# A change to a kernel

A Trainium2 kernel in Tile. Each change is traced through the code before it is run; then its result is given, and at the end why.

## The inputs

From the reference program:

~~~python
D_MODEL = 1024
BATCH = 1
SEQ = 1024
DEPTH = 1
N_MIXERS = 4
QBLOCK = 128
NORM_EPS = 1e-6
NEG_BIG = -1e30
F32 = jnp.float32
DA_HEADS = 8
DA_HEAD_DIM = 64
DA_IN_WIDTH = 3 * DA_HEADS * 2 * DA_HEAD_DIM
NSA_HEADS = 16
NSA_KV_GROUPS = 2
NSA_HEAD_DIM = 64
NSA_QBLOCK = 64
CMP_BLOCK = 32
CMP_STRIDE = 16
CMP_HIDDEN = 256
SEL_BLOCK = 64
N_SELECT = 8
WINDOW = 512
NSA_IN_WIDTH = NSA_HEADS * NSA_HEAD_DIM + 6 * NSA_KV_GROUPS * NSA_HEAD_DIM + 3 * NSA_HEADS
GDN_HEADS = 8
GDN_HEAD_DIM = 128
GDN_CHUNK = 64
GDN_IN_WIDTH = 4 * GDN_HEADS * GDN_HEAD_DIM + 2 * GDN_HEADS
CONV_WIDTH = 4
LRU_WIDTH = D_MODEL
LRU_BLOCKS = 4
LRU_C = 8.0
N_GROUPS = 4
EXPERTS_PER_GROUP = 4
N_EXPERTS = N_GROUPS * EXPERTS_PER_GROUP
TOP_K_IN_GROUP = 2
D_EXPERT = 512
kernel_name = 'hybrid_interleaved_diffattn_nsa_gdn_rglru_hmoe'
~~~

The reference program's inputs, by name, type and shape:

~~~text
x: float32 [1, 1024, 1024]
norm_mix: float32 [1, 1024]
norm_ffn: float32 [1, 1024]
da_w_in: float32 [1, 1024, 3072]
da_q_norm: float32 [1, 64]
da_k_norm: float32 [1, 64]
da_lambda_q1: float32 [1, 64]
da_lambda_k1: float32 [1, 64]
da_lambda_q2: float32 [1, 64]
da_lambda_k2: float32 [1, 64]
da_subln: float32 [1, 128]
da_w_out: float32 [1, 1024, 1024]
nsa_w_in: float32 [0, 1024, 1840]
nsa_q_norm: float32 [0, 64]
nsa_k_norm: float32 [0, 3, 64]
nsa_cmp_pos: float32 [0, 2, 32, 64]
nsa_cmp_w1: float32 [0, 2, 2048, 256]
nsa_cmp_w2: float32 [0, 2, 256, 64]
nsa_w_out: float32 [0, 1024, 1024]
gdn_w_in: float32 [0, 1024, 4112]
gdn_conv_w: float32 [0, 4, 3072]
gdn_a_log: float32 [0, 8]
gdn_dt_bias: float32 [0, 8]
gdn_out_norm: float32 [0, 128]
gdn_w_out: float32 [0, 1024, 1024]
lru_w_in: float32 [0, 1024, 2048]
lru_conv_w: float32 [0, 4, 1024]
lru_conv_b: float32 [0, 1024]
lru_w_a: float32 [0, 4, 256, 256]
lru_b_a: float32 [0, 1024]
lru_w_x: float32 [0, 4, 256, 256]
lru_b_x: float32 [0, 1024]
lru_lambda: float32 [0, 1024]
lru_w_out: float32 [0, 1024, 1024]
moe_w_group: float32 [1, 1024, 4]
moe_b_group: float32 [1, 4]
moe_w_router: float32 [1, 1024, 16]
moe_b_router: float32 [1, 16]
moe_w_gate: float32 [1, 16, 1024, 512]
moe_w_up: float32 [1, 16, 1024, 512]
moe_w_down: float32 [1, 16, 512, 1024]
~~~

## The kernel

This version passes the check below. Parts that the changes do not touch are left out, as marked.

~~~python
from contextlib import ExitStack
import concourse.bass as bass
import concourse.tile as tile
from concourse import mybir
from concourse._compat import with_exitstack
F32 = mybir.dt.float32
F32R = mybir.dt.float32r
BF = mybir.dt.bfloat16
I32 = mybir.dt.int32
AF = mybir.ActivationFunctionType
OP = mybir.AluOpType
AX = mybir.AxisListType
PSUM = bass.MemoryType.PSUM
DRAM = bass.MemoryType.DRAM
T = 1024
D = 1024
H = 8
NT = T // 128
NK = D // 128
LAMBDA_INIT = 0.2
EPS = 1e-6
NE = 16
FE = 512
CAP = 140
REM = CAP - 128
XW = D + NE
RSQRT_MAGIC = 0x5F3759DF
@with_exitstack
def trunk_layer_kernel(ctx, tc, a, out, dbg=None):
    nc = tc.nc
    vec, act, pool, pe, sp = nc.vector, nc.scalar, nc.gpsimd, nc.tensor, nc.sync
    ctx.enter_context(tc.manual_schedule())
    cst = ctx.enter_context(tc.tile_pool(name="cst", bufs=1))
    dram = ctx.enter_context(tc.tile_pool(name="dram", bufs=1, space=DRAM))
    def f(ap):
        return ap.bitcast(F32)
    uid = [0]
    def rsqrt(src, n, pl, tag, eng=None, bufs=2):
        eng = eng or pool
        t = pl.tile([128, 2, n], F32, name="rs_" + tag, bufs=bufs)
        y, u = t[:, 0], t[:, 1]
        eng.tensor_scalar(y.bitcast(I32), src.bitcast(I32), -0.5, float(RSQRT_MAGIC), op0=OP.mult, op1=OP.add)
        for _ in range(3):
            eng.tensor_mul(u, y, y)
            if eng is pool:
                eng.tensor_mul(u, u, src)
                eng.tensor_scalar(u, u, -0.5, 1.5, op0=OP.mult, op1=OP.add)
                eng.tensor_mul(y, y, u)
            else:
                eng.scalar_tensor_tensor(u, u, -0.5, src, op0=OP.mult, op1=OP.mult)
                eng.scalar_tensor_tensor(y, u, 1.5, y, op0=OP.add, op1=OP.mult)
        return y
    ident = cst.tile([128, 128], F32, name="ident")
# ... lines 54 to 56 left out
    o_dram = dram.tile([H - 2, 128, T], F32, name="o_dram")
    xn_dram = dram.tile([T, XW], F32, name="xn_dram")
    xin = a["x"].rearrange("b (t p) d -> (b t) p d", p=128)
    w_in = a["da_w_in"].rearrange("o (c p) (s h e) -> p (o c) s h e", p=128, s=3, h=H)
    big = ctx.enter_context(tc.tile_pool(name="big", bufs=8))
    wp = ctx.enter_context(tc.tile_pool(name="wp", bufs=11))
    def big_tile(shape, dt, name):
        return big.tile(shape, dt, name=name, tag="b8")
    def w_tile(shape, dt, name):
        return wp.tile(shape, dt, name=name, tag="w")
    rt = ctx.enter_context(tc.tile_pool(name="rt", bufs=1))
    wr = rt.tile([128, NK, 20], F32, name="wr")
    b20 = rt.tile([128, 20], F32, name="b20")
    gcol = rt.tile([128, NK], F32, name="gcol")
    ramp = rt.tile([128, 4], F32, name="ramp")
    before = rt.tile([128, 128], BF, name="before")
    ones = rt.tile([128, 128], BF, name="ones")
    slot1 = rt.tile([128, CAP], BF, name="slot1")
    tokp = rt.tile([128, NT, 4], BF, name="tokp")
    dump = rt.tile([128, 2], F32, name="dump")
    rmask = rt.tile([128, 4], F32, name="rmask")
    thr = rt.tile([128, 8], F32, name="thr")
    rank1 = rt.tile([128, NT, NE], F32, name="rank1")
    cnt1 = rt.tile([128, NE], F32, name="cnt1")
    ia = rt.tile([128, NE, 4], F32, name="ia")
    ir = rt.tile([128, 4, 4], F32, name="ir")
    gidx = rt.tile([128, NE + 4], I32, name="gidx")
    sidx = rt.tile([128, NE + 4], I32, name="sidx")
    nround = rt.tile([128, 1], I32, name="nround")
    def routing_constants():
# ... lines 87 to 101 left out
        pool.affine_select(before, ones, pattern=[[1, 128]], compare_op=OP.is_gt, fill=0.0,
                           base=0, channel_multiplier=-1)
        pool.memset(rmask, 1.0)
        pool.affine_select(rmask, rmask, pattern=[[-REM, 4]], compare_op=OP.is_ge, fill=0.0,
                           base=0, channel_multiplier=1)
        pool.affine_select(rmask, rmask, pattern=[[REM, 4]], compare_op=OP.is_ge, fill=0.0,
                           base=REM - 1, channel_multiplier=-1)
        pool.iota(tokp[:, :, 0], pattern=[[1, NT]], base=0, channel_multiplier=0, **imp)
        pool.iota(tokp[:, :, 1], pattern=[[0, NT]], base=0, channel_multiplier=1, **imp)
# ... lines 111 to 113 left out
    def index_masks(t):
        pm = w_tile([128, NE * CAP], BF, "pm")
        def main(e):
            vec.tensor_scalar(pm[:, e * 128:e * 128 + 128], slot1[:, :128], rank1[:, t, e:e + 1], None,
                              op0=OP.is_equal)
        def rem():
            vec.tensor_tensor(pm[:, NE * 128:].rearrange("p (b j s) -> p b j s", b=4, j=4),
                              slot1[:, None, None, 128:].to_broadcast([128, 4, 4, REM]),
                              rank1[:, t].rearrange("p (j b) -> p b j", b=4)[:, :, :, None].to_broadcast([128, 4, 4, REM]),
                              op=OP.is_equal)
        return pm, [lambda: main(order[0]), rem] + [lambda e=e: main(e) for e in order[1:]]
    def index_add(t, pm, ps_pool, tag, first, part=None):
        ps = ps_pool.tile([128, NE + 4, 4], F32, name="ix", tag=tag, bufs=1)
        lo, hi = {None: (0, NE), 0: (0, 1), 1: (1, NE)}[part]
        for e in range(lo, hi):
            pe.matmul(ps[:, e], lhsT=pm[:, e * 128:e * 128 + 128], rhs=tokp[:, t], start=True, stop=True)
        if part != 1:
            for b in range(4):
                m = NE * 128 + b * 4 * REM
                pe.matmul(ps[:4 * REM, NE + b], lhsT=pm[:, m:m + 4 * REM], rhs=tokp[:, t], start=True, stop=True)
        if first:
            vec.tensor_copy(ia, ps[:, :NE])
            vec.tensor_copy(ir[:4 * REM], ps[:4 * REM, NE:])
        else:
            vec.tensor_add(ia[:, lo:hi], ps[:, lo:hi], ia[:, lo:hi])
            if part != 1:
                vec.tensor_add(ir[:4 * REM], ps[:4 * REM, NE:], ir[:4 * REM])
    def gather_index(lo, hi):
        src, p = (ia[:, lo:hi], 128) if hi <= NE else (ir, 4 * REM)
        u = rt.tile([128, NE], F32, name="ixu", bufs=2)[:p, :hi - lo]
        vec.scalar_tensor_tensor(u, src[:p, :, 0], 128.0, src[:p, :, 1], op0=OP.mult, op1=OP.add)
        vec.tensor_copy(gidx[:p, lo:hi], u)
    def scatter_index():
        for p, lo, n, src in ((128, 0, NE, ia), (4 * REM, NE, 4, ir)):
            u = rt.tile([128, 2, NE], F32, name="ixs", bufs=2)
            tok, d = u[:p, 0, :n], u[:p, 1, :n]
            vec.scalar_tensor_tensor(tok, src[:p, :, 0], 128.0, src[:p, :, 1], op0=OP.mult, op1=OP.add)
            vec.tensor_scalar(d, src[:p, :, 2], dump[:p, 1:2], dump[:p, 0:1], op0=OP.mult, op1=OP.add)
            vec.tensor_add(sidx[:p, lo:lo + n], tok, d)
    hT = {}
    es_ps, es_att = ExitStack(), ExitStack()
    if True:
        psS = es_ps.enter_context(tc.tile_pool(name="psS", bufs=2, space=PSUM))
        psQ = es_ps.enter_context(tc.tile_pool(name="psQ", bufs=1, space=PSUM))
        att = es_att.enter_context(tc.tile_pool(name="att", bufs=1))
        bias = att.tile([128, T], F32, name="bias")
# ... lines 160 to 163 left out
        W = {}
        WC = ((0, 3), (3, 6), (6, 8))
        def load_w(h):
            for j, (c0, c1) in enumerate(WC):
                if j < 2:
                    r = w_tile([128, 3, 384], F32, "wraw")
                else:
                    r = att.tile([128, 2, 384], F32, name="wraw2")
                for c in range(c0, c1):
                    sp.dma_start(r[:, c - c0].rearrange("p (s e) -> p s e", s=3), w_in[:, c, :, h, :])
                W["r", h, j] = r
        def split_w(h, c):
            j = c // 3
            if c % 3 == 0:
                W["H", h, j] = w_tile([128, 3, 384], F32R, "wH")
                W["L", h, j] = w_tile([128, 3, 384], F32R, "wL")
            wh, wl, r = W["H", h, j][:, c % 3], W["L", h, j][:, c % 3], W["r", h, j][:, c % 3]
            g = gm[:, c:c + 1]
            act.activation(wh, r, AF.Copy, scale=g)
            vec.scalar_tensor_tensor(wl, r, g, f(wh), op0=OP.mult, op1=OP.subtract)
        xt, RX = {}, {}
        def load_x(t):
            xt[t] = w_tile([128, D], F32, "xraw")
            sp.dma_start(xt[t], xin[t])
        def norm_x(tiles, eng):
            n = len(tiles)
            ss = att.tile([128, 2], F32, name="ssx", bufs=2)[:, :n]
            for i, t in enumerate(tiles):
                sq = att.tile([128, D], F32, name="sqx", tag="pdT", bufs=2)
                act.activation(sq, xt[t], AF.Square, accum_out=ss[:, i:i + 1])
            eng.tensor_scalar(ss, ss, 1.0 / D, EPS, op0=OP.mult, op1=OP.add)
            r = rsqrt(ss, n, att, f"x{n}", eng, 8)
            for i, t in enumerate(tiles):
                RX[t] = r[:, i:i + 1]
        def transpose_x(t):
# ... lines 199 to 201 left out
            if t % 2 and t < 4:
                p8 = psS.tile([128, NK, 128], F32, name="tp8", tag="sc")
            for g in range(2):
                ps = p8[:, 4 * g:4 * g + 4] if t % 2 and t < 4 else psQ.tile([128, 4, 128], F32, name="tp", bufs=2)
# ... lines 206 to 213 left out
        gm8 = att.tile([NK, 128], F32, name="gm8")
        sp.dma_start(gm8, a["norm_mix"].rearrange("o (c p) -> (o c) p", p=128))
        gm = att.tile([128, NK], F32, name="gm")
        gq = att.tile([128, 2], F32, name="gq")
        sub08 = cst.tile([128, 1], F32, name="sub08")
        nlam = cst.tile([128, 1], F32, name="nlam")
        AH, AL, KM, VV = {}, {}, {}, {}
        QK, SS = {}, {}
        LEAD = 4
        def qkv(h, t, part):
            if part == 0:
                if h == 0 and t < LEAD and t % 2:
                    qkv.ps = psQ.tile([128, 384], F32, name="qkv", tag="po", bufs=1)
                elif (8 * h + t >= LEAD and (t - LEAD) % NT in (0, 2)):
                    qkv.ps = psS.tile([128, 384], F32, name="qkv", tag="sc")
                else:
                    qkv.ps = psQ.tile([128, 384], F32, name="qkv", tag="qkv", bufs=1)
            ps = qkv.ps
            for c in range(4 * part, 4 * part + 4):
                for x, w in ((0, "H"), (0, "L"), (1, "H")):
                    pe.matmul(ps, lhsT=hT[t][:, x, c], rhs=W[w, h, c // 3][:, c % 3],
                              start=(c == 0 and x == 0 and w == "H"), stop=(c == 7 and x == 1))
            if part == 1:
                rs = RX[t]
                if t % 2 == 0:
                    QK[h, t // 2] = att.tile([128, 2, 4, 64], F32, name="qk", bufs=2)
                    SS[h, t // 2] = att.tile([128, 2, 4], F32, name="ssq", bufs=2)
                qk = QK[h, t // 2][:, t % 2]
                act.activation(qk.rearrange("p a b -> p (a b)"), ps[:, :256], AF.Copy, scale=rs)
                v = att.tile([128, 2, 128], F32R, name="vHL", bufs=13)
                vb = att.tile([128, 128], BF, name="vb", bufs=13)
# ... lines 245 to 247 left out
                sq = att.tile([128, 4, 64], F32, name="sqk")
# ... lines 249 to 251 left out
        QN = {}
        def qk_norm(h, p):
            ss = SS.pop((h, p)).rearrange("p a b -> p (a b)")
            pool.tensor_scalar(ss, ss, 1.0 / 64, EPS, op0=OP.mult, op1=OP.add)
            rs = rsqrt(ss, 8, att, "qk").rearrange("p (a b) -> p a b", a=2)
            qk = QK.pop((h, p))
            qn = att.tile([128, 2, 4, 2, 64], F32, name="qn")
            QN[h, p] = qn
            for j in range(2):
                pool.tensor_mul(qn[:, j], qk[:, j][:, :, None, :].to_broadcast([128, 4, 2, 64]),
                                rs[:, j][:, :, None, None].to_broadcast([128, 4, 2, 64]))
        def qk_transpose(h, p):
            qn = QN.pop((h, p))
            if p == 0:
                KM[h] = att.tile([128, 2, T], F32R, name="KM")
            ahp = att.tile([128, 2, 2, 128], F32R, name="AH", bufs=2)
            alp = att.tile([128, 2, 2, 128], F32R, name="AL", bufs=2)
            both = []
            for j in range(2):
                ps = psQ.tile([128, 4, 128], F32, name="tp", bufs=2)
# ... lines 272 to 283 left out
        S, SC, PDT, OU, SM = {}, {}, {}, {}, {}
        def scores(h, t):
            w = 128 * (t + 1)
            n = 1 if w <= 512 else 2
            wc = w // n
            st = [att.tile([128, T], F32, name=f"st{c}", bufs=2 - c) for c in range(2)]
            S[h, t] = st[0]
            if h not in SM:
                SM[h] = att.tile([128, NT, 4], F32, name="sm", bufs=2)
            sm = SM[h][:, t]
            nm = att.tile([128, 2], F32, name="nm", bufs=2)
            tiles = []
            for c in range(2):
                if n == 2 or c == 0:
                    p2 = psS.tile([128, 2, 512], F32, name="sc")
                ps = p2 if n == 2 else p2[:, c:c + 1]
                tiles.append(ps)
                for k in range(n):
# ... lines 302 to 305 left out
        def biased(h, t, c):
            st, sm, nm, tiles, n, wc, w = SC[h, t]
            sv = st[c][:, :w].rearrange("p (n w) -> p n w", n=n)
            bv = bias[:, T - w:].rearrange("p (n w) -> p n w", n=n)
            vec.tensor_tensor_reduce(sv, tiles[c][:, :n, :wc], bv, -1.0, 3e38, OP.add, OP.min, nm[:, c:c + 1])
        def expo(h, t, c):
            st, sm, nm, tiles, n, wc, w = SC[h, t]
            act.activation(st[c][:, :w], st[c][:, :w], AF.Exp, scale=-1.0, bias=nm[:, c:c + 1],
                           accum_out=sm[:, c:c + 1])
        def combine(h, t):
            st, sm, nm, tiles, n, wc, w = SC.pop((h, t))
            vec.reciprocal(sm[:, 2:3], sm[:, 1:2])
            vec.scalar_tensor_tensor(sm[:, 3:4], sm[:, 0:1], nlam, sm[:, 2:3], op0=OP.mult, op1=OP.mult)
            vec.scalar_tensor_tensor(st[0][:, :w], st[1][:, :w], sm[:, 3:4], st[0][:, :w],
                                     op0=OP.mult, op1=OP.add)
        def pd_transpose(h, t):
            st = S.pop((h, t))
            ph = att.tile([128, NT, 128], F32R, name="pdH", tag="pdT", bufs=2)
            pl = att.tile([128, NT, 128], BF, name="pdL", bufs=2)
            PDT[h, t] = ph, pl
            for g in range(0, t + 1, 4):
                n = min(4, t + 1 - g)
                ps = psQ.tile([128, 4, 128], F32, name="tp", tag="po" if t < 4 else "tp", bufs=1 if t < 4 else 2)
                for k in range(n):
                    pe.transpose(ps[:, k], st[:, (g + k) * 128:(g + k + 1) * 128], ident)
                act.activation(ph[:, g:g + n], ps[:, :n], AF.Copy)
                vec.tensor_sub(pl[:, g:g + n], ps[:, :n], f(ph[:, g:g + n]))
        def pv(h, t):
            if h not in OU:
                OU[h] = {}, att.tile([128, NT], F32, name="sso", bufs=2)
            ou, sso = OU[h]
            if t % 4 == 0:
                ou[t // 4] = att.tile([128, 4, 128], F32, name="ou", bufs=3)
            ph, pl = PDT.pop((h, t))
            ps = psQ.tile([128, 2, 128], F32, name="po", bufs=1)
# ... lines 341 to 353 left out
            sq = att.tile([128, 128], F32, name="sqo")
            act.activation(sq, o, AF.Square, accum_out=sso[:, t:t + 1])
        ON = {}
        def o_norm(h):
            ou, sso = OU[h]
            sm = SM.pop(h)
            e = att.tile([128, 2, NT], F32, name="epso")
            pool.tensor_mul(e[:, 0], sm[:, :, 0], sm[:, :, 0])
            pool.tensor_scalar(e[:, 0], e[:, 0], EPS, None, op0=OP.mult)
            pool.tensor_scalar(e[:, 1], sso, 1.0 / 128, None, op0=OP.mult)
            pool.tensor_add(e[:, 0], e[:, 0], e[:, 1])
            r = rsqrt(e[:, 0], NT, att, "o")
            for g in range(2):
                pool.tensor_mul(ou[g], ou[g], r[:, 4 * g:4 * g + 4, None].to_broadcast([128, 4, 128]))
        def o_transpose(h):
            ou, sso = OU.pop(h)
            oT = att.tile([128, T], F32, name="oT")
            for g in range(2):
                ps = psQ.tile([128, 4, 128], F32, name="tp", bufs=2)
                for k in range(4):
                    pe.transpose(ps[:, k], ou[g][:, k], ident)
                act.activation(oT[:, 512 * g:512 * g + 512], ps.rearrange("p a b -> p (a b)"), AF.Copy,
                               scale=sub08)
            ON[h] = oT
            if h < H - 2:
                sp.dma_start(o_dram[h], oT)
# ... lines 380 to 382 left out
        def load_gain():
            R["gain"] = w_tile([128, D], F32, "gffn")
            g = a["norm_ffn"]
            sp.dma_start(R["gain"], bass.AP(tensor=g.tensor, offset=g.offset, ap=[[0, 128], [1, D]]))
        def load_wout(k):
            wo["r", k] = w_tile([128, 2, 512], F32, "woraw")
            c, d = 2 * (k % 4), 512 * (k // 4)
            sp.dma_start(wo["r", k], w_out[:, c:c + 2, d:d + 512])
        def split_wout(k):
            wo[k] = big_tile([128, 2, 2, 512], F32R, "wo")
            r = wo.pop(("r", k))
            act.activation(wo[k][:, 0], r, AF.Copy)
            vec.tensor_sub(wo[k][:, 1], r, f(wo[k][:, 0]))
        def load_o(t):
            ORAW[t] = att.tile([128, H - 2, 128], F32, name="oraw")
            sp.dma_start(ORAW[t], o_view[:, :H - 2, t * 128:(t + 1) * 128])
        def load_res(t):
            xr[t] = w_tile([128, D], F32, "xres")
            sp.dma_start(xr[t], xin[t])
        def prep_o(t):
            oh = w_tile([128, H, 128], F32R, "oH")
            r = ORAW.pop(t)
            ol = w_tile([128, H, 128], F32R, "oL")
            for dst, src in ((slice(0, H - 2), r), (slice(H - 2, H - 1), ON[H - 2][:, None, t * 128:(t + 1) * 128])):
                act.activation(oh[:, dst], src, AF.Copy)
                vec.tensor_sub(ol[:, dst], src, f(oh[:, dst]))
            ot[t] = oh, ol
        def o_norm1(t):
            ou, sso = OU[H - 1]
            s0 = SM[H - 1][:, t, 0:1]
            e = att.tile([128, 2], F32, name="eps1", bufs=2)
            pool.tensor_mul(e[:, 0:1], s0, s0)
            pool.tensor_scalar(e[:, 0:1], e[:, 0:1], EPS, None, op0=OP.mult)
            pool.tensor_scalar(e[:, 1:2], sso[:, t:t + 1], 1.0 / 128, None, op0=OP.mult)
            pool.tensor_add(e[:, 0:1], e[:, 0:1], e[:, 1:2])
            r = rsqrt(e[:, 0:1], 1, att, "o1")
            o = ou[t // 4][:, t % 4]
            pool.tensor_scalar(o, o, r, None, op0=OP.mult)
        def o_transpose1(t):
            ou, sso = OU[H - 1]
            oh, ol = ot[t]
            ps = psQ.tile([128, 4, 128], F32, name="tp", bufs=2)
            pe.transpose(ps[:, 0], ou[t // 4][:, t % 4], ident)
            act.activation(oh[:, H - 1], ps[:, 0], AF.Copy, scale=sub08)
            vec.scalar_tensor_tensor(ol[:, H - 1], ps[:, 0], sub08, f(oh[:, H - 1]),
                                     op0=OP.mult, op1=OP.subtract)
        def out_proj(t, half, c0=0, c1=NK):
            if c0 == 0:
                if t < 4 or half == 0:
                    out_proj.ps = psQ.tile([128, 512], F32, name="op", tag="qkv", bufs=1)
                else:
                    out_proj.ps = psS.tile([128, 512], F32, name="op", tag="sc")
            ps = out_proj.ps
            oh, ol = ot[t]
            hs = slice(512 * half, 512 * half + 512)
            for c in range(c0, c1):
                for o, w in ((oh, 0), (oh, 1), (ol, 0)):
                    pe.matmul(ps, lhsT=o[:, c], rhs=wo[4 * half + c // 2][:, w, c % 2],
                              start=(c == 0 and o is oh and w == 0), stop=(c == NK - 1 and o is ol))
            if c1 == NK:
                vec.tensor_add(xr[t][:, hs], ps, xr[t][:, hs])
        R = {}
        def square(t, half=None):
            if t not in R:
                R[t] = w_tile([128, XW], F32, "xn"), rt.tile([128, 2], F32, name="ss2", bufs=2)
            xn, ss = R[t]
            cs, k = (slice(0, D), 0) if half is None else (slice(512 * half, 512 * half + 512), half)
            junk = xn[:, cs] if half is None else R["T", t][0][:, 4:].rearrange("p a b -> p (a b)")
            act.activation(junk, xr[t][:, cs], AF.Square, accum_out=ss[:, k:k + 1])
        def residual(t):
            ot.pop(t)
            x2 = xr[t]
            sp.dma_start(out[t * 128:(t + 1) * 128], x2)
            if t == NT - 1:
                sp.dma_start(out[T:], x2)
                return
            square(t)
            xn, ss = R[t]
            pool.tensor_scalar(ss[:, 0:1], ss[:, 0:1], 1.0 / D, EPS, op0=OP.mult, op1=OP.add)
            R[t] = xn, rsqrt(ss[:, 0:1], 1, rt, "x2")
        def times_gain(t, x, q):
            pool.tensor_mul(R[t][0][:, :D].rearrange("p (c q) -> p c q", q=128)[:, :, q], x[:, :, q],
                            R["gain"].rearrange("p (q c) -> p c q", c=NK)[:, :, q])
        def route_x(t, halves=(0, 1)):
            if 0 in halves:
                if t < 5:
                    xT = att.tile([128, NK, 128], F32, name="x2T", tag="pdT", bufs=2)
                else:
                    xT = w_tile([128, NK, 128], F32, "x2T")
                R["T", t] = xT, psS.tile([128, NK, 128], F32, name="tp8", tag="sc")
            xT, ps = R["T", t]
            for k in range(4 * halves[0], 4 * halves[-1] + 4):
                pe.transpose(ps[:, k], xr[t][:, k * 128:(k + 1) * 128], ident)
            for g in halves:
                act.activation(xT[:, 4 * g:4 * g + 4], ps[:, 4 * g:4 * g + 4], AF.Copy)
        def logits(t, c0=0, c1=NK):
            if c0 == 0:
                R["l", t] = psQ.tile([128, 32], F32, name="lg", tag="tp", bufs=2)
            for c in range(c0, c1):
                pe.matmul(R["l", t][:, :20], lhsT=R["T", t][0][:, c], rhs=wr[:, c], start=(c == 0), stop=(c == NK - 1))
        fill = []
        class Interleaved:
            def __getattr__(self, name):
                def call(*args, **kw):
                    r = getattr(nc.vector, name)(*args, **kw)
                    if fill:
                        fill.pop(0)()
                    return r
                return call
        def flush():
            while fill:
                fill.pop(0)()
        def route(t):
            if t >= 0:
                logits(t)
                route_b(t)
            flush()
        iv = Interleaved()
        def first_of(eq, name):
            w = rt.tile([128, 5], F32, name=name, bufs=2)
            iv.tensor_tensor_reduce(w[:, :4], eq, ramp, 1.0, 0.0, OP.mult, OP.max, w[:, 4:5])
            iv.tensor_scalar(w[:, :4], w[:, :4], w[:, 4:5], None, op0=OP.is_equal)
            return w[:, :4]
        def route_b(t):
# ... lines 507 to 509 left out
            lg = rt.tile([128, 20], F32, name="lg", bufs=2)
            iv.scalar_tensor_tensor(lg, ps[:, :20], rs, b20, op0=OP.mult, op1=OP.add)
            if t < NT - 1:
                act.activation(xn[:, :D].rearrange("p (c q) -> p q c", q=128), x2.rearrange("p (q c) -> p q c", c=NK),
                               AF.Copy, scale=rs)
                times_gain(t, xn[:, :D].rearrange("p (c q) -> p c q", q=128), slice(0, 128))
            else:
                act.activation(xn[:, :D], xn[:, :D], AF.Copy, scale=rs)
                sp.dma_start(xn_dram[t * 128:(t + 1) * 128, :D], xn[:, :D])
            l16 = lg[:, 4:].rearrange("p (g e) -> p g e", g=4)
            s = rt.tile([128, 8], F32, name="rs", bufs=2)
            e4 = rt.tile([128, 4], F32, name="e4", bufs=2)
            eq = rt.tile([128, 4], F32, name="eq", bufs=2)
            m = rt.tile([128, 4, 4], F32, name="mx4", bufs=2)
            k = rt.tile([128, 4, 4, 4], F32, name="k16", bufs=2)
            o1, o2, l2, c = (k[:, i] for i in range(4))
            sel = rt.tile([128, 4, 4], BF, name="sel", bufs=2)
            rampb = ramp[:, None, :].to_broadcast([128, 4, 4])
            def wide(x):
                return x[:, :, None].to_broadcast([128, 4, 4])
# ... lines 530 to 543 left out
            iv.tensor_tensor_reduce(e4, og, m[:, 3], 1.0, 0.0, OP.mult, OP.add, s[:, 3:4])
            iv.tensor_reduce(m[:, 1], o2, axis=AX.X, op=OP.max)
            act.activation(s[:, 4:5], s[:, 3:4], AF.Exp)
            iv.reciprocal(s[:, 2:3], s[:, 1:2])
            iv.tensor_tensor(o2, o2, wide(m[:, 1]), op=OP.is_equal)
            iv.tensor_scalar(s[:, 5:6], s[:, 4:5], 1.0, None, op0=OP.add)
            iv.tensor_add(c, o1, o2)
            iv.reciprocal(s[:, 5:6], s[:, 5:6])
            iv.tensor_mul(sel, c, wide(og))
            iv.tensor_mul(s[:, 5:6], s[:, 5:6], s[:, 2:3])
            iv.tensor_mul(s[:, 6:7], s[:, 5:6], s[:, 4:5])
            iv.tensor_scalar(c, o1, s[:, 5:6], None, op0=OP.mult)
            iv.scalar_tensor_tensor(c, o2, s[:, 6:7], c, op0=OP.mult, op1=OP.add)
            iv.tensor_mul(xn[:, D:].rearrange("p (g e) -> p g e", g=4), c, wide(og))
            if t < NT - 1:
                sp.dma_start(xn_dram[t * 128:(t + 1) * 128], xn)
            else:
                sp.dma_start(xn_dram[t * 128:(t + 1) * 128, D:], xn[:, D:])
            R[t] = sel.rearrange("p g e -> p (g e)")
        def route_r(t):
            sv = R.pop(t)
            ps = psQ.tile([128, 32], F32, name="rk", tag="tp", bufs=2)
            pe.matmul(ps[:, :16], lhsT=before, rhs=sv, start=True, stop=True)
            pe.matmul(ps[:, 16:], lhsT=ones, rhs=sv, start=True, stop=True)
            r = rt.tile([128, NE], F32, name="rk1", bufs=2)
            vec.tensor_add(r, ps[:, :16], cnt1)
            vec.tensor_mul(rank1[:, t], r, sv)
            vec.tensor_add(cnt1, ps[:, 16:], cnt1)
            R["pm", t], todo = index_masks(t)
            fill.extend(todo)
        def route_i(t, part=None, tag="po"):
            index_add(t, R["pm", t], psQ, tag, t == 0, part)
        def load_params():
            load_params.lqk = lqk = w_tile([128, 4, 64], F32, "lqk")
            with nc.allow_non_contiguous_dma(reason="small vectors"):
                for i, n in enumerate(("da_lambda_q1", "da_lambda_k1", "da_lambda_q2", "da_lambda_k2")):
                    sp.dma_start(lqk[:, i], bass.AP(tensor=a[n].tensor, offset=a[n].offset, ap=[[0, 128], [1, 64]]))
                for i, n in enumerate(("da_q_norm", "da_k_norm")):
                    for s in range(2):
                        sp.dma_start(gq[64 * s:64 * s + 64, i:i + 1], a[n].rearrange("o d -> d o"))
                sp.dma_start(sub08, a["da_subln"].rearrange("o d -> d o"))
        def lambda_and_gains():
            ld = att.tile([128, 2], F32, name="ld")
            lqk = load_params.lqk
            lj = w_tile([128, 64], F32, "lj")
            for i in range(2):
                vec.tensor_tensor_reduce(lj, lqk[:, 2 * i], lqk[:, 2 * i + 1], 1.0, 0.0, OP.mult, OP.add, ld[:, i:i + 1])
            act.activation(ld, ld, AF.Exp)
            vec.scalar_tensor_tensor(nlam, ld[:, 1:2], -LAMBDA_INIT, ld[:, 0:1], op0=OP.add, op1=OP.subtract)
            vec.scalar_tensor_tensor(gq[:, 0:1], gq[:, 0:1], 0.125, gq[:, 1:2], op0=OP.mult, op1=OP.mult)
            vec.tensor_scalar(sub08, sub08, 1.0 - LAMBDA_INIT, None, op0=OP.mult)
        load_x(0)
        load_w(0)
        load_x(1)
        load_x(2)
        load_x(3)
        load_x(4)
        ps = psQ.tile([128, 4, 128], F32, name="tp", bufs=2)
        pe.transpose(ps[:, 0, :NK], gm8, ident[:NK, :NK])
        vec.tensor_copy(gm, ps[:, 0, :NK])
        transpose_x(0)
        for c in range(NK):
            split_w(0, c)
        norm_x([0], pool)
        def on(f_, g, *args):
            if 0 <= g < NT * H:
                f_(g // NT, g % NT, *args)
        def on1(f_, t, *args):
            if 0 <= t < NT:
                f_(t, *args)
        E0, LATE = NT * H - LEAD, 5
        def more_tokens(q):
            if q + 2 < NT:
                transpose_x(q + 2)
                for tiles in {0: [(2, 3)], 1: [(4, 5)], 3: [(6, 7)]}.get(q, ()):
                    norm_x(tiles, pool)
                if q + 5 < NT:
                    load_x(q + 5)
        def crossings(g, h, t):
            if g % 2 and 0 <= g + 1 < NT * H:
                qk_transpose((g + 1) // NT, (g + 1) % NT // 2)
            if t == (4 if h < H - 1 else 3) and 0 < h < H:
                o_transpose(h - 1)
        for g in range(-LEAD, E0 + LATE):
            h, t = divmod(g, NT)
            q = g + LEAD
            e = g - E0
            if t == 0 and 0 <= h < H:
                vec.tensor_scalar(bias, bias, 0.5, None, op0=OP.mult)
            on(scores, g)
            on(biased, g, 0)
            if g > 2:
                crossings(g, h, t)
            on(expo, g, 0)
            on(biased, g, 1)
            if e >= 0:
                on1(out_proj, e, 0)
            on(qkv, q, 0)
            on(pd_transpose, g - 1)
            on(expo, g, 1)
            on(combine, g)
            if 0 <= h < H - 1:
                if h == 0:
                    chunks = {0: (0, 1), 1: (2,), 2: (3, 4), 3: (5, 6, 7)}.get(t, ())
                else:
                    chunks = {0: (3,), 1: (4,), 2: (5,), 3: (6, 7)}.get(t, ())
                for c in chunks:
                    split_w(h + 1, c)
            if t >= 5 and 0 <= h < H - 2:
                split_w(h + 2, t - 5)
            if 0 < e + NT < NT:
                c = e + NT - 1
                split_wout(c)
                if c + 4 < NK:
                    load_wout(c + 4)
            if e == -1:
                prep_o(0)
            if e >= 0:
                on1(route_x, e - 1)
                on1(route_i, e - 3)
                on1(route_r, e - 2)
                on1(prep_o, e + 1)
                on1(o_transpose1, e + 1)
                on1(load_o, e + 2)
                on1(load_res, e + 1)
                on1(out_proj, e, 1)
                route(e - 1)
                on1(residual, e)
            if q == 0:
                transpose_x(1)
                norm_x([1], pool)
            if g <= 2:
                crossings(g, h, t)
            on(qkv, q, 1)
            on(pv, g - 1)
            if q == 0:
                more_tokens(q)
            if q % 2 and q < NT * H:
                qk_norm(q // NT, q % NT // 2)
            if t == (1 if h < H - 1 else 0) and 0 < h < H:
                o_norm(h - 1)
            if q > 0:
                more_tokens(q)
            if g == -LEAD:
                load_params()
            if g == -LEAD + 1:
                lambda_and_gains()
                load_w(1)
            if e == -2:
                load_o(0)
            if g == 9:
                routing_constants()
            if t == 3 and 0 <= h < H - 2:
                load_w(h + 2)
            if g == E0 - NT - 1:
                load_gain()
                for c in range(4):
                    load_wout(c)
            if e == -1:
                split_wout(NK - 1)
                o_transpose1(0)
                load_o(1)
                load_res(0)
            on1(o_norm1, g - 1 - NT * (H - 1))
        def late(e):
            out_proj(e, 0, 0, 4)
            route_x(e - 1)
            route_i(e - 3)
            route_r(e - 2)
            flush()
            if e == LATE:
                prep_o(e + 1)
                o_transpose1(e + 1)
                load_o(e + 2)
            if e + 1 < NT:
                load_res(e + 1)
            out_proj(e, 0, 4, NK)
            route(e - 1)
            out_proj(e, 1)
            residual(e)
        def last(start):
            t = NT - 1
            out_proj(t, 0, 0, 4)
            route_x(t - 1)
            route_i(t - 3)
            route_r(t - 2)
            flush()
            out_proj(t, 0, 4, NK)
            start(0)
            route(t - 1)
            start(1)
            out_proj(t, 1, 0, 4)
            route_x(t, (0,))
            square(t, 0)
            xn, ss = R[t]
            pool.tensor_scalar(ss[:, 0:1], ss[:, 0:1], 1.0 / D, EPS, op0=OP.mult, op1=OP.add)
            x2 = xr[t].rearrange("p (q c) -> p c q", c=NK)
            times_gain(t, x2, slice(0, 64))
            start(2)
            route_i(t - 2)
            out_proj(t, 1, 4, NK)
            square(t, 1)
            logits(t, 0, 4)
            route_x(t, (1,))
            logits(t, 4)
            residual(t)
            times_gain(t, x2, slice(64, 128))
            route_r(t - 1)
            iv.scalar_tensor_tensor(ss[:, 1:2], ss[:, 1:2], 1.0 / D, ss[:, 0:1], op0=OP.mult, op1=OP.add)
            R[t] = xn, rsqrt(ss[:, 1:2], 1, rt, "x2", iv)
            start(3)
            route_b(t)
            start(4)
            flush()
            route_i(t - 1)
            route_r(t)
            fill.pop(0)()
            fill.pop(0)()
            route_i(t, 0)
            gather_index(0, 1)
            gather_index(NE, NE + 4)
            start(5)
            flush()
            route_i(t, 1, "qkv")
            gather_index(1, NE)
            scatter_index()
            es_ps.close()
        late(LATE)
        prep_o(LATE + 2)
        o_transpose1(LATE + 2)
        es_att.close()
    wg = a["moe_w_gate"].rearrange("o e (p c) f -> p (o e) c f", p=128)
    wu = a["moe_w_up"].rearrange("o e (p c) f -> p (o e) c f", p=128)
    wd = a["moe_w_down"].rearrange("o e (c p) d -> p (o e) c d", p=128)
    def moe_round(index):
        with ExitStack() as es:
            mo = es.enter_context(tc.tile_pool(name="mo", bufs=1))
            tiles = [(0, 0), (0, 1)]
            for n in range(NE - 1):
                tiles += [(n, 2), (n, 3), (n + 1, 0), (n + 1, 1), (n, 4), (n, 5)]
            tiles[-2:-2] = [(NE - 1, 2), (NE - 1, 3)]
            tiles += [(NE - 1, 4), (NE - 1, 5)]
            LA, NR = 4, 5
            raw, WH, WL, X, Y, HX, XR, YR = {}, {}, {}, {}, {}, {}, {}, {}
            def load(g):
                if g >= len(tiles):
                    return
                n, k = tiles[g]
                e = order[n]
                r = mo.tile([128, 4, 512], F32, name="raw", bufs=5)
                raw[g] = r
                if k < 4:
                    sp.dma_start(r, (wg, wu)[k // 2][:, e, 4 * (k % 2):4 * (k % 2) + 4])
                else:
                    sp.dma_start(r, wd[:, e, :, 512 * (k - 4):512 * (k - 4) + 512])
            def split_h(g):
                if g < len(tiles):
                    WH[g] = big_tile([128, 4, 512], F32R, "mH")
                    act.activation(WH[g], raw[g], AF.Copy)
            def split_l(g):
                if g < len(tiles):
                    for i, eng in enumerate((pool, vec)):
                        split_half(g, i, eng)
            def split_half(g, i, eng):
                if i == 0:
                    WL[g] = mo.tile([128, 4, 512], BF, name="mL", bufs=4)
                cs = slice(2 * i, 2 * i + 2)
                eng.tensor_sub(WL[g][:, cs], raw[g][:, cs], f(WH[g])[:, cs])
            def ahead(g):
                split_h(g + LA + 1)
                split_l(g + LA)
                load(g + LA + 4)
            def gather(n):
                e = order[n]
                x = w_tile([128, XW], F32, "xg")
                pool.indirect_dma_start(out=x, out_offset=None, in_=xn_dram[:, :],
                                        in_offset=bass.IndirectOffsetOnAxis(ap=gidx[:, e:e + 1], axis=0))
                X["g", n] = x
            def gather_rem(b):
                x = w_tile([128, XW], F32, "xgr")
                pool.indirect_dma_start(out=x[:4 * REM], out_offset=None, in_=xn_dram[:, :],
                                        in_offset=bass.IndirectOffsetOnAxis(ap=gidx[:4 * REM, NE + b:NE + b + 1], axis=0))
                X["gr", b] = x
            def xpose_rem(b):
                x = X["gr", b]
                p = ps.tile([128, NK, 4 * REM], F32, name="tp", bufs=2)
                for c in range(NK):
                    pe.transpose(p[:, c], x[:4 * REM, c * 128:(c + 1) * 128], ident[:4 * REM, :4 * REM])
                xr = mo.tile([128, NK, 4 * REM], F32, name="xr")
                act.activation(xr, p, AF.Copy)
                cr = mo.tile([128, 5], F32, name="cr", bufs=2)
                vec.tensor_tensor_reduce(cr[:4 * REM, :4], x[:4 * REM, D + b::4], rmask[:4 * REM], 1.0, 0.0,
                                         OP.mult, OP.add, cr[:4 * REM, 4:5])
                XR[b] = xr, cr
            def xpose(n):
                x = X["g", n]
                xT = mo.tile([128, NK, 2, CAP], F32R, name="xT", bufs=2)
                xb = mo.tile([128, NK, CAP], BF, name="xb", bufs=2)
                tp = []
                for g in range(2):
                    tp.append(ps.tile([128, 4, 128], F32, name="tp", bufs=2))
                    for k in range(4):
                        c = 4 * g + k
                        pe.transpose(tp[g][:, k], x[:, c * 128:(c + 1) * 128], ident)
                def rest():
                    for g in range(2):
                        gs = slice(4 * g, 4 * g + 4)
                        act.activation(xT[:, gs, 0, :128], tp[g], AF.Copy)
                        vec.tensor_sub(xT[:, gs, 1, :128], tp[g], f(xT[:, gs, 0, :128]))
                    b, j = divmod(n, 4)
                    r = XR[b][0][:, :, REM * j:REM * j + REM]
                    act.activation(xT[:, :, 0, 128:], r, AF.Copy)
                    vec.tensor_sub(xT[:, :, 1, 128:], r, f(xT[:, :, 0, 128:]))
                    vec.tensor_copy(xb, f(xT[:, :, 0]))
                    X["T", n] = xT, xb
                return rest
            def products(g, res, rhs, rb, c0, nc_):
                wh, wl = WH.pop(g), WL.pop(g)
                def high(i, c):
                    pe.matmul(res[i // 2][:, i % 2, :2 * CAP], lhsT=wh[:, c - c0, 128 * i:128 * i + 128],
                              rhs=rhs[:, c].rearrange("p a b -> p (a b)"),
                              start=(c == 0), stop=(c == nc_ - 1), skip_group_check=True)
                def low(i, c):
                    pe.matmul(res[i // 2][:, i % 2, :CAP], lhsT=wl[:, c - c0, 128 * i:128 * i + 128], rhs=rb[:, c],
                              start=False, stop=False, skip_group_check=True)
                for j in range(0, 4, 2):
                    for i in range(j, j + 2):
                        for c in range(c0, c0 + 3):
                            high(i, c)
                    for i in range(j, j + 2):
                        for c in range(c0, c0 + 4):
                            low(i, c)
                    for i in range(j, j + 2):
                        high(i, c0 + 3)
            def results():
                return [ps.tile([128, 2, 512], F32, name="gu", bufs=3) for _ in range(2)]
            def sums(res):
                return [p[:, :, :2 * CAP].rearrange("p i (h n) -> p i n h", h=2) for p in res]
            pos, done_h, done_l = [0], [LA + 1], [LA]
            def prepare(g):
                lead = LA - (g >= 48)
                r = (g - 2) % 6
                while done_l[0] <= g + lead + [0, 0, 0, 0, 0, 0][r]:
                    if done_h[0] <= done_l[0]:
                        split_h(done_h[0])
                        done_h[0] += 1
                    split_l(done_l[0])
                    load(done_l[0] + NR)
                    done_l[0] += 1
                while done_h[0] <= g + lead + 1 + [0, 0, 0, 0, 0, -1][r]:
                    split_h(done_h[0])
                    done_h[0] += 1
            def half(res, rhs, rb, c0, nc_, behind=None):
                g = pos[0]
                pos[0] += 1
                products(g, res, rhs, rb, c0, nc_)
                if behind:
                    behind()
                prepare(g)
            GT = {}
            def gate(n):
                def silu():
                    GT[n] = []
                    for p in sums(res):
                        gt = mo.tile([128, 2, CAP], F32, name="gt", bufs=2)
                        vec.tensor_reduce(gt, p, axis=AX.X, op=OP.add)
                        act.activation(gt, gt, AF.Silu)
                        GT[n].append(gt)
                xT, xb = X["T", n]
                res = results()
                half(res, xT, xb, 0, NK)
                half(res, xT, xb, 4, NK, silu)
            def up(n, first, second):
                def hidden():
                    if b:
                        b()
                    HX[n] = hx, hb = w_tile([128, 4, 2, CAP], F32R, "hx"), mo.tile([128, 4, CAP], BF, name="hb", bufs=2)
                    for i, p in enumerate(sums(res)):
                        ut = mo.tile([128, 2, CAP], F32, name="ut", bufs=2)
                        qs = slice(2 * i, 2 * i + 2)
                        vec.tensor_reduce(ut, p, axis=AX.X, op=OP.add)
                        vec.tensor_mul(ut, GT[n][i], ut)
                        act.activation(hx[:, qs, 0], ut, AF.Copy)
                        vec.tensor_sub(hx[:, qs, 1], ut, f(hx[:, qs, 0]))
                        vec.tensor_copy(hb[:, qs], f(hx[:, qs, 0]))
                xT, xb = X["T", n]
                res = results()
                a_ = first() if first else None
                half(res, xT, xb, 0, NK, a_)
                b = second() if second else None
                half(res, xT, xb, 4, NK, hidden)
            def down(n, q, first=None):
                def out_():
                    if a_:
                        a_()
                    for i, p in enumerate(sums(res)):
                        vec.tensor_reduce(Y[n][:, 4 * q + 2 * i:4 * q + 2 * i + 2], p, axis=AX.X, op=OP.add)
                if q == 0:
                    Y[n] = w_tile([128, NK, CAP], F32, "yT")
                res = results()
                a_ = first() if first else None
                half(res, *HX[n], 0, 4, out_)
            def finish(n):
                b, j = divmod(n, 4)
                y = Y.pop(n)
                if j == 0:
                    YR[b] = mo.tile([128, NK, 4, REM], F32, name="yr", bufs=2)
                pool.tensor_copy(YR[b][:, :, j], y[:, :, 128:])
                return add(lambda c: y[:, c, :128], 128, order[n], X["g", n][:, D + order[n]:D + order[n] + 1])
            def finish_rem(b):
                yr = YR.pop(b)
                return add(lambda c: yr[:, c].rearrange("p a b -> p (a b)"), 4 * REM, NE + b, XR[b][1][:4 * REM, 4:5])
            def add(part, m, col, cw):
                tp = []
                for g in range(2):
                    tp.append(ps.tile([128, 4, 128], F32, name="tp", bufs=2))
                    for k in range(4):
                        pe.transpose(tp[g][:m, k], part(4 * g + k), ident)
                def rest():
                    yo = w_tile([128, D], F32, "yo")
                    for g in range(2):
                        act.activation(yo[:m, 512 * g:512 * g + 512], tp[g][:m].rearrange("p a b -> p (a b)"), AF.Copy,
                                       scale=cw)
                    pool.indirect_dma_start(out=out[:, :], out_offset=bass.IndirectOffsetOnAxis(ap=sidx[:m, col:col + 1], axis=0),
                                            in_=yo[:m], in_offset=None, compute_op=OP.add)
                return rest
            def start(part):
                if part == 0:
                    split_h(0)
                elif part == 1:
                    split_half(0, 0, pool)
                    split_half(0, 1, pool)
                    load(0 + NR)
                    split_h(1)
                elif part == 2:
                    split_h(2)
                elif part == 3:
                    split_half(1, 0, pool)
                    split_half(1, 1, pool)
                    load(1 + NR)
                    split_h(3)
                    split_h(4)
                    split_half(2, 0, pool)
                elif part == 4:
                    split_half(2, 1, pool)
                    load(2 + NR)
                else:
                    gather(0)
                    gather_rem(0)
            for g in range(NR):
                load(g)
            index(start)
            split_l(3)
            load(3 + NR)
            gather(1)
            ps = es.enter_context(tc.tile_pool(name="psm", bufs=1, space=PSUM))
            xpose_rem(0)
            xpose(0)()
            for g in range(4, LA):
                split_l(g)
                load(g + NR)
                split_h(g + 1)
            def after(n):
                if n % 4 == 1 and n > 1:
                    finish_rem(n // 4 - 1)()
                if n % 4 == 2 and n + 2 < NE:
                    xpose_rem(n // 4 + 1)
            gate(0)
            for n in range(NE - 1):
                up(n, lambda: xpose(n + 1), (lambda: finish(n - 1)) if n else None)
                if n + 2 < NE:
                    gather(n + 2)
                    if n % 4 == 1 and n + 3 < NE:
                        gather_rem((n + 3) // 4)
                gate(n + 1)
                if n == NE - 2:
                    up(NE - 1, None, None)
                down(n, 0)
                after(n)
                down(n, 1)
            n = NE - 1
            down(n, 0, lambda: finish(n - 1))
            down(n, 1)
            finish(n)()
            finish_rem(n // 4)()
    def general_rounds():
        mx = rt.tile([128, 10], F32, name="mx")
        vec.tensor_reduce(mx[:, 0:1], cnt1, axis=AX.X, op=OP.max)
        vec.tensor_scalar(mx[:, 1:9], thr, 1.0, mx[:, 0:1], op0=OP.add, op1=OP.is_lt)
        vec.tensor_reduce(mx[:, 9:10], mx[:, 1:9], axis=AX.X, op=OP.add)
        vec.tensor_copy(nround, mx[:, 9:10])
        n = nc.values_load(nround[0:1, 0:1], min_val=0, max_val=8)
        with tc.For_i(0, n):
            vec.tensor_scalar(rank1, rank1, -float(CAP), None, op0=OP.add)
            moe_round(next_index)
    def next_index(start):
        with tc.tile_pool(name="psi", bufs=1, space=PSUM) as psi:
            for t in range(NT):
                pm, todo = index_masks(t)
                for do in todo:
                    do()
                index_add(t, pm, psi, "ix", t == 0)
        gather_index(0, NE)
        gather_index(NE, NE + 4)
        scatter_index()
        for part in range(6):
            start(part)
    def first_index(start):
        for e in range(LATE + 1, NT - 1):
            late(e)
        last(start)
    moe_round(first_index)
    general_rounds()
_INS = ["x", "norm_mix", "norm_ffn", "da_w_in", "da_q_norm", "da_k_norm", "da_lambda_q1", "da_lambda_k1",
        "da_lambda_q2", "da_lambda_k2", "da_subln", "da_w_out", "moe_w_group", "moe_b_group", "moe_w_router",
        "moe_b_router", "moe_w_gate", "moe_w_up", "moe_w_down"]
def kernel(**inputs):
    import numpy as _np
    import concourse.bacc as _bacc
    from concourse.bass_utils import run_bass_kernel_spmd as _run
    nc = _bacc.Bacc("TRN2", target_bir_lowering=False, num_devices=1)
    arrays, aps = {}, {}
    for name in _INS:
        v = _np.ascontiguousarray(inputs[name])
        arrays[f"in_{name}_dram"] = v
        aps[name] = nc.dram_tensor(f"in_{name}_dram", v.shape, mybir.dt.from_np(v.dtype), kind="ExternalInput").ap()
    out = nc.dram_tensor("out_0_dram", (T + 128, D), F32, kind="ExternalOutput").ap()
    with tile.TileContext(nc) as tc:
        trunk_layer_kernel(tc, aps, out)
    r = _run(nc, [arrays], core_ids=[0])
    return r.results[0]["out_0_dram"][:T].reshape(1, T, D)
~~~

## The check

Each version is built for the chip and then run in the instruction-level simulator with its race detector on. The run must end, and the outputs must be finite and agree with the reference within bounds. A version can fail by a data race, a semaphore race, a deadlock, NaN or inf, wrong values, a read of memory that it has not written, or a refusal by the build. The simulator fills memory that was never written with NaN and refuses most reads of bytes that still belong to an earlier tile. Tile gives a tile its slot at its first write; tiles of one tag take their slots in the order in which the code first writes them, while other ready work may be reordered; a deadlock over slots is found when the kernel is built.

## Change 1, to the kernel above

~~~diff
--- before.py
+++ after.py
@@ -739,8 +739,8 @@
             pool.tensor_scalar(ss[:, 0:1], ss[:, 0:1], 1.0 / D, EPS, op0=OP.mult, op1=OP.add)
             x2 = xr[t].rearrange("p (q c) -> p c q", c=NK)
             times_gain(t, x2, slice(0, 64))
+            route_i(t - 2)
             start(2)
-            route_i(t - 2)
             out_proj(t, 1, 4, NK)
             square(t, 1)
             logits(t, 0, 4)
@@ -972,24 +972,23 @@
                     split_h(0)
                 elif part == 1:
                     split_half(0, 0, pool)
-                    split_half(0, 1, pool)
+                elif part == 2:
+                    split_half(0, 1, vec)
                     load(0 + NR)
-                    split_h(1)
-                elif part == 2:
-                    split_h(2)
                 elif part == 3:
+                    for g in range(1, 4):
+                        split_h(g)
                     split_half(1, 0, pool)
                     split_half(1, 1, pool)
+                elif part == 4:
                     load(1 + NR)
-                    split_h(3)
                     split_h(4)
                     split_half(2, 0, pool)
-                elif part == 4:
                     split_half(2, 1, pool)
-                    load(2 + NR)
                 else:
                     gather(0)
                     gather_rem(0)
+                    load(2 + NR)
             for g in range(NR):
                 load(g)
             index(start)
@@ -997,8 +996,9 @@
             load(3 + NR)
             gather(1)
             ps = es.enter_context(tc.tile_pool(name="psm", bufs=1, space=PSUM))
+            rest = xpose(0)
             xpose_rem(0)
-            xpose(0)()
+            rest()
             for g in range(4, LA):
                 split_l(g)
                 load(g + NR)
~~~

### Trace

1. The diff, hunk by hunk.
   - `last`: `route_i(t - 2)` moves ahead of `start(2)`. It touches PSUM tag `po`, `ia`, `ir` and `R["pm", 5]`.
   - `start`: the six parts are redistributed. `split_half(0, 1, ...)` goes from `pool` to `vec`, `split_h(1)` to `split_h(3)` go to part 3, `split_h(4)` to part 4, and `load(5)`, `load(6)`, `load(7)` to parts 2, 4 and 5. Tags: `raw` (5 slots), `mL` (4), `b8` (8).
   - `moe_round`: `xpose(0)` is called before `xpose_rem(0)`, and its `rest` after it. PSUM tag `tp`, `bufs=2`; also `xT`, `xb`, `xr`, `cr`.

2. Does the moved `route_i(5)` read masks that are not yet written? `route_r(t - 2)` puts the mask closures in `fill`, and the `flush()` right after empties it. `start(0)`, `route(6)` and `start(1)` all come later. `index_add` for token tile 5 then accumulates into `ia` between tiles 4 and 6, as before. Nothing in `start(2)` writes `ia`, `ir` or the `po` tile. Closed.

3. Can the `raw` ring stall? Tiles 0 to 4 fill the five slots in the `for g in range(NR)` loop. `load(5)` needs raw[0] free: its readers are `split_h(0)` (part 0), half 0 (part 1) and half 1 (part 2, the line before the load). `load(6)` needs raw[1]: `split_h(1)` and both halves are in part 3, the load in part 4. `load(7)` needs raw[2]: `split_h(2)` in part 3, halves in part 4, load in part 5. `load(8)` follows `split_l(3)`. Every reader precedes its load.

4. Do the `b8` slots come free in time? `wo[0]` to `wo[3]` serve half 0 and `wo[4]` to `wo[7]` half 1. mH[0] in part 0 follows `out_proj(t, 0, 4, NK)`. mH[1] to mH[4] now follow `out_proj(t, 1, 4, NK)`, which only delays them. No cycle.

5. Are the low parts whole? WL[0] is allocated in part 1 by `if i == 0`, and half 1 in part 2 writes columns 2:4. WL[1] is made in part 3, WL[2] in part 4, WL[3] by `split_l(3)`: four tiles in four `mL` slots. Each `WH[g]` is set before its subtraction: 0 in part 0, 1 to 3 at the head of part 3. `vec.tensor_sub` has SBUF operands on all 128 partitions, so both inputs start in the same quadrant, which is legal on VectorE. `done_h = 5`, `done_l = 4` still match. In `next_index`, `for part in range(6)` runs the same order.

6. Is `XR[0]` present when `rest()` reads it? `rest` evaluates `XR[b][0]` when called, after `xpose_rem(0)` stored it. The Python name resolves.

7. How many `tp` tiles are live at once? `xpose(0)` appends two tiles, A and B, and its eight PE transposes write them. With `bufs=2` that fills the tag. Their readers are in `rest`: `act.activation(xT[:, gs, 0, :128], tp[g], AF.Copy)` and the matching `vec.tensor_sub`. None has been issued when `xpose_rem(0)` does `p = ps.tile([128, NK, 4 * REM], F32, name="tp", bufs=2)`, third tile C, whose first write `pe.transpose(p[:, c], ...)` needs A's slot.

8. Can A be released first? A is released after its ACT copy and VectorE subtraction. On ACT the written order is `act.activation(xr, p, AF.Copy)`, then the copy of A. The Trainium skill states that ScalarE is strict FIFO. So the xr copy waits for C's transposes, C waits for A's release, and A's release needs the ACT copy that stands behind the xr copy. The cycle closes.

9. Could ready work be hoisted out of it? The copy of A depends only on its transposes and on a free `xT` slot, so a scheduler free to reorder could issue it ahead. The kernel opens with `ctx.enter_context(tc.manual_schedule())`, which points to the written order being kept. Before the change C came first and was drained by the xr copy, so A and B never waited on a later reader. Elsewhere, `up` runs `rest` inside `half` before `finish` takes two more tiles, so at most two are pending.

10. Is there PSUM space for a third slot? `gu` holds 3 tiles of 2 banks and `tp` 2 of 1 bank, 8 banks in all, so C must reuse a slot.

11. Steps 2 to 6 close. The one fault is the slot cycle at `xpose_rem(0)`, met while the first round is scheduled and present again inside `general_rounds`. The forecast is a deadlock over the `tp` slots, found by the build; the remaining doubt is reordering of the copy of A.

Verdict before the run: it deadlocks (chance of passing: 6 in 100).

### Result

The version deadlocked.

~~~text
DeadlockException: Deadlock detected!
Tile tp_8911 (needed by I-8912, InstMatmult from kernel.py::831) is waiting for a slot of tag 'tp' (without tag= or offset=, a tile's tag is its name) of pool 'psm' (bufs=2); all of that tag's slots are held by tp_8901, tp_8906.
Tile mL_8965 (needed by I-8966, InstTensorTensor from kernel.py::811) is waiting for a slot of tag 'mL' (without tag= or offset=, a tile's tag is its name) of pool 'mo' (bufs=4); all of that tag's slots are held by mL_8607, mL_8728, mL_8782, mL_8887.
Tile raw_8968 (needed by I-8969, InstDMACopy from kernel.py::796) is waiting for a slot of tag 'raw' (without tag= or offset=, a tile's tag is its name) of pool 'mo' (bufs=5); all of that tag's slots are held by raw_8284, raw_8658, raw_8778, raw_8840, raw_8890.
If the tiles on a line above must be live at the same time, raise bufs= for their tag or give some of them another tag.
  line 1071, in kernel: with tile.TileContext(nc) as tc:
~~~

## Trying a fix

Steps 7 and 8 found it: tp_8901 and tp_8906 are A and B, and tp_8911, wanted by I-8912, is C of xpose_rem(0). The mL_8965 and raw_8968 lines are likely later prefetches stalled behind it. C needs another slot; gu is still unused there.

~~~diff
--- before.py
+++ after.py
@@ -825,7 +825,7 @@
                                         in_offset=bass.IndirectOffsetOnAxis(ap=gidx[:4 * REM, NE + b:NE + b + 1], axis=0))
                 X["gr", b] = x
-            def xpose_rem(b):
+            def xpose_rem(b, tag="tp", bufs=2):
                 x = X["gr", b]
-                p = ps.tile([128, NK, 4 * REM], F32, name="tp", bufs=2)
+                p = ps.tile([128, NK, 4 * REM], F32, name="tp", tag=tag, bufs=bufs)
                 for c in range(NK):
                     pe.transpose(p[:, c], x[:4 * REM, c * 128:(c + 1) * 128], ident[:4 * REM, :4 * REM])
@@ -998,5 +998,5 @@
             ps = es.enter_context(tc.tile_pool(name="psm", bufs=1, space=PSUM))
             rest = xpose(0)
-            xpose_rem(0)
+            xpose_rem(0, "gu", 3)
             rest()
             for g in range(4, LA):
~~~

C now takes one of three empty gu slots, so the xr copy can run and rest() then drains A and B. C needs 8 * 48 * 4 = 1536 bytes, within the two-bank slot, so PSUM stays at 8 banks. gate(0) finds two other gu slots, and C is free before up(0) needs more. Later remainders keep tp. The remaining risk is a fault in the redistributed start parts that the deadlock hid. Chance of passing: 88 in 100.

The patched version passed the check.

The pass confirms the `tp` cycle as the fault. The patch cures it: C waits for no `tp` slot, and `xpose(0)` still goes first. No hunk was tested alone, and the patched version was not run on a chip. It gives up no part of the change; C borrows a `gu` slot, free at that point. Issuing the `tp[g]` copies of `rest` before `xpose_rem(0)`, with only its remainder part after, should break the cycle too, but that was not run.

## Why change 1 failed

The deciding rule, that a tile waits until a slot of its tag is released, comes from the message.

Before the change, `xpose_rem(0)` came first, with the copy that drains its tile written before `xpose(0)`. The first tile of `xpose(0)` took the other slot, and its second tile took the drained one. `rest` also reads `XR[0]`, so it cannot be moved whole ahead of `xpose_rem(0)`.

On a chip. The build stops while the instructions are being ordered, so no program exists and nothing reaches a chip.

The trace in hindsight. Steps 7 and 8 decided it.

Step 9 left open whether the copy of the first tile could be issued ahead of the `xr` copy; the deadlock settles that it was not. Its reading of `manual_schedule()` was a guess about the builder.

Step 3 closed the `raw` ring and step 5 the `mL` ring. Both tags appear in the message, but the patched version leaves those lines alone and passes, so the closings stand.

To carry over. When a producer that leaves its tiles undrained is moved ahead of another user of the same tag, count the tiles live before the deferred reader is issued and compare with `bufs`. A count above `bufs` deadlocks where that reader stands behind work that needs the extra tile.
